# A change to a kernel

A Trainium2 kernel in raw Bass. Each change is traced through the code before it is run; then its result is given, and at the end why.

## The inputs

From the reference program:

~~~python
D_MODEL = 1024
BATCH = 1
SEQ = 2048
DEPTH = 1
DEC_BATCH = 8
DEC_SEQ = 1
PAST_LEN = 16384
PAGE_SIZE = 128
HEAD_DIM = 128
RET_HEADS = 4
RET_W = RET_HEADS * HEAD_DIM
MLA_HEADS = 4
MLA_NOPE = 128
MLA_ROPE = 64
MLA_V = 128
MLA_W = MLA_HEADS * MLA_V
Q_LORA = 384
KV_LORA = 256
MEM_HEADS = 4
MEM_W = MEM_HEADS * HEAD_DIM
N_MEM = 256
D_MIX = RET_W + MLA_W + MEM_W
RET_CHUNK = 128
Q_BLOCK = 128
ROPE_BASE = 10000.0
EPS = 1e-6
MLA_SCALE = (MLA_NOPE + MLA_ROPE) ** -0.5
MEM_SCALE = HEAD_DIM ** -0.5
IN_SIZES = (RET_W, RET_W, RET_W, Q_LORA, KV_LORA, MLA_ROPE, MEM_W, D_MIX)
D_IN = RET_W * 3 + Q_LORA + KV_LORA + MLA_ROPE + MEM_W + D_MIX
kernel_name = 'hybrid_retention_mla_memory_step'
_drawn_inputs = setup_inputs
def setup_inputs(seed: int = 0) -> dict:
    key = jax.random.key(seed)
    ks = jax.random.split(key, 24)
    f32 = jnp.float32
    N_PAGES = PAST_LEN // PAGE_SIZE
    n_used = DEC_BATCH * N_PAGES
    N_PHYS = n_used + n_used // 4
    nrm = lambda k, shape, scale: jax.random.normal(k, shape, f32) * scale
    gain = lambda k, shape: 1.0 + 0.02 * jax.random.normal(k, shape, f32)
    perm = jax.random.permutation(ks[6], N_PHYS)
    page_table = perm[:n_used].reshape(DEC_BATCH, N_PAGES).astype(jnp.int32)
    return {
        'x_prompt': nrm(ks[0], (BATCH, SEQ, D_MODEL), 1.0),
        'x_sample': nrm(ks[1], (DEC_BATCH, DEC_SEQ, D_MODEL), 1.0),
        'mem_prompt': nrm(ks[2], (BATCH, N_MEM, D_MODEL), 1.0),
        'cache_ckv': nrm(ks[3], (DEPTH, N_PHYS, PAGE_SIZE, KV_LORA), 1.0),
        'cache_kpe': nrm(ks[4], (DEPTH, N_PHYS, PAGE_SIZE, MLA_ROPE), 1.0),
        'page_table': page_table,
        'state_ret': nrm(ks[5], (DEPTH, DEC_BATCH, RET_HEADS, HEAD_DIM, HEAD_DIM), 0.1),
        'cache_mem_k': nrm(ks[7], (DEPTH, DEC_BATCH, N_MEM, MEM_HEADS, HEAD_DIM), 1.0),
        'cache_mem_v': nrm(ks[8], (DEPTH, DEC_BATCH, N_MEM, MEM_HEADS, HEAD_DIM), 1.0),
        'norm_g': gain(ks[9], (DEPTH, D_MODEL)),
        'w_in': nrm(ks[10], (DEPTH, D_MODEL, D_IN), D_MODEL ** -0.5),
        'ret_gn_g': gain(ks[11], (DEPTH, RET_W)),
        'mla_qnorm_g': gain(ks[12], (DEPTH, Q_LORA)),
        'w_uq': nrm(ks[13], (DEPTH, Q_LORA, MLA_HEADS, MLA_NOPE + MLA_ROPE), Q_LORA ** -0.5),
        'w_uk': nrm(ks[14], (DEPTH, KV_LORA, MLA_HEADS, MLA_NOPE), KV_LORA ** -0.5),
        'mla_kvnorm_g': gain(ks[15], (DEPTH, KV_LORA)),
        'w_uv': nrm(ks[16], (DEPTH, KV_LORA, MLA_HEADS, MLA_V), KV_LORA ** -0.5),
        'mem_norm_g': gain(ks[17], (DEPTH, D_MODEL)),
        'w_mem_kv': nrm(ks[18], (DEPTH, D_MODEL, 2 * MEM_W), D_MODEL ** -0.5),
        'w_out': nrm(ks[19], (DEPTH, D_MIX, D_MODEL), D_MIX ** -0.5),
        'final_norm_g': gain(ks[20], (D_MODEL,)),
    }
def setup_inputs(seed=0):
    import zlib
    import numpy as np
    out = dict(_drawn_inputs(seed))
    spreads = {}
    factors = {'cache_ckv': 8.0,
     'cache_kpe': 8.0,
     'ret_gn_g': 71.991,
     'mla_qnorm_g': 8.0,
     'mla_kvnorm_g': 8.994,
     'mem_norm_g': 23.714,
     'final_norm_g': 25.174,
     'cache_mem_k': 7.934,
     'cache_mem_v': 6.682}
    for name, (base, spread) in spreads.items():
        noise = np.random.default_rng([zlib.crc32(name.encode()), seed]).standard_normal(out[name].shape)
        drawn = base * np.exp(spread * noise) if base else spread * noise
        out[name] = __import__('jax').numpy.asarray(drawn.astype(out[name].dtype))
    for name, factor in factors.items():
        out[name] = (out[name] * factor).astype(out[name].dtype)
    return out
~~~

## The kernel

This version passes the check below. Parts that the changes do not touch are left out, as marked.

~~~python
from contextlib import ExitStack
import numpy as np
import concourse.bass as bass
from concourse import mybir
F32 = mybir.dt.float32
F32R = mybir.dt.float32r
I32 = mybir.dt.int32
ALU = mybir.AluOpType
ACT = mybir.ActivationFunctionType
AX_X = mybir.AxisListType.X
RMAX = bass.bass_isa.ReduceOp.max
P = 128
# ... lines 13 to 15 left out
PAST = 16384
PAGE = 128
# ... lines 18 to 31 left out
MLA_SCALE = float((HD + ROPE) ** -0.5)
MEM_SCALE = float(HD ** -0.5)
# ... lines 34 to 40 left out
class Room:
# ... lines 42 to 44 left out
    def sb(self, name, shape, dt=F32):
        return self.ctx.enter_context(self.nc.sbuf_tensor(f"{self.tag}_{name}", shape, dt))
    def ps(self, name, shape, dt=F32):
        return self.ctx.enter_context(self.nc.psum_tensor(f"{self.tag}_{name}", shape, dt))
    def sem(self, name):
        self.sems.append(self.nc.alloc_semaphore(f"{self.tag}_{name}"))
        return self.sems[-1]
# ... lines 52 to 54 left out
def linker(eng, sem):
    c = Count()
    def link(ins):
        ins.then_inc(sem, 1)
        eng.wait_ge(sem, c.up())
    link.count = c
    return link
def inverse_root(dve, link, v, r, a):
    link(dve.tensor_scalar(a.bitcast(I32), v.bitcast(I32), 1, None, ALU.logical_shift_right))
    link(dve.tensor_scalar(r.bitcast(I32), a.bitcast(I32), -1.0, float(0x5F3759DF), ALU.mult, ALU.add))
    for _ in range(3):
        link(dve.scalar_tensor_tensor(a, r, -0.5, r, ALU.mult, ALU.mult))
        link(dve.tensor_tensor(a, a, v, ALU.mult))
        link(dve.scalar_tensor_tensor(r, a, 1.5, r, ALU.add, ALU.mult))
def rms_scale(dve, link, x, square, stat, n):
    link(dve.tensor_tensor_reduce(out=square, in0=x, in1=x, scale=1.0, scalar=0.0, op0=ALU.mult, op1=ALU.add,
                                  accum_out=stat[:, 0:1]))
    link(dve.tensor_scalar(stat[:, 1:2], stat[:, 0:1], 1.0 / n, EPS, ALU.mult, ALU.add))
    inverse_root(dve, link, stat[:, 1:2], stat[:, 2:3], stat[:, 3:4])
def memory_keys_values(nc, t):
    with ExitStack() as ctx:
# ... lines 76 to 90 left out
        with nc.Block() as block:
            @block.sync
            def _(sp):
# ... lines 94 to 107 left out
            def _(dve):
                link = linker(dve, chain)
# ... lines 110 to 118 left out
            def _(act):
# ... lines 120 to 126 left out
            def _(pe):
# ... lines 128 to 169 left out
def project(nc, t):
    with ExitStack() as ctx:
# ... lines 172 to 179 left out
        with ExitStack() as ctx2:
# ... lines 181 to 198 left out
            with nc.Block() as block:
                @block.sync
                def _(sp):
# ... lines 202 to 210 left out
                def _(pool):
# ... lines 212 to 216 left out
                def _(dve):
                    link = linker(dve, chain)
# ... lines 219 to 223 left out
                    for g in range(GROUPS_X):
                        j = g % 2
                        dve.wait_ge(sum_ok, QUAD * (g + 1))
                        link(dve.tensor_scalar(stat[:, j, 0, :], total[:, QUAD * g:QUAD * (g + 1)], 1.0 / D, EPS,
                                               ALU.mult, ALU.add))
                        inverse_root(dve, link, stat[:, j, 0, :], stat[:, j, 1, :], stat[:, j, 2, :])
# ... lines 230 to 245 left out
                def _(act):
# ... lines 247 to 263 left out
                def _(pe):
# ... lines 265 to 295 left out
        with nc.Block() as block:
            @block.gpsimd
            def _(pool):
# ... lines 299 to 303 left out
            def _(sp):
# ... lines 305 to 343 left out
            def _(act):
# ... lines 345 to 374 left out
            def _(dve):
# ... lines 376 to 381 left out
                def rotate(n):
# ... lines 383 to 401 left out
                    dve.tensor_tensor(turned[:, y % 2, :, :], by_cos[:, :, :], by_sin[:, :, :], ALU.add).then_inc(turned_ok, 1)
# ... lines 403 to 422 left out
            def _(pe):
                for s, (kind, c0, w) in enumerate(STRIPES):
                    j = s % 2
                    pe.wait_ge(w_lo, s + 1)
                    for n in range(first_tile[s], first_tile[s + 1]):
# ... lines 428 to 431 left out
                        for k in range(KD):
                            for x, wt in ((xh, wh), (xh, wl), (xl, wh)):
                                flags = dict(start=(k == 0 and x is xh and wt is wh), stop=(k == KD - 1 and x is xl))
# ... lines 435 to 443 left out
                    for k in range(KD):
                        for x, wt in ((sh, wh), (sh, wl), (sl, wh)):
                            mm = pe.matmul(ps_row[:, j, 0:w], x[:, k, :], wt[:, j, k, 0:w],
                                           start=(k == 0 and x is sh and wt is wh), stop=(k == KD - 1 and x is sl))
# ... lines 448 to 450 left out
        self.sem = sem
# ... lines 452 to 458 left out
NORM = ("squares", "root", "norm")
TASKS = ("cqT", "ckvT", "qpe", "qnT", "knT", "val", "qaT", "qbT")
def prompt_latent_attention(nc, t):
    with ExitStack() as ctx:
# ... lines 463 to 538 left out
        with nc.Block() as block:
            @block.sync
            def _(sp):
# ... lines 542 to 577 left out
            def _(dve):
                link = linker(dve, chain)
# ... lines 580 to 590 left out
                def squares(b):
# ... lines 592 to 594 left out
                    for n, (x, w) in enumerate(((cq, QL), (ckv, KVL))):
                        link(dve.tensor_tensor_reduce(out=square[:, 0:w], in0=x, in1=x, scale=1.0, scalar=0.0, op0=ALU.mult,
                                                      op1=ALU.add, accum_out=stat[:, n:n + 1]))
                        link(dve.tensor_scalar(stat[:, 2 + n:3 + n], stat[:, n:n + 1], 1.0 / w, EPS, ALU.mult, ALU.add))
                def norm(b):
# ... lines 600 to 610 left out
                    link(dve.tensor_tensor(kpe[:, j, :], k_cos[:, :], k_sin[:, :], ALU.add))
                    link(dve.tensor_copy(k_parts[:, 0, :], kpe[:, j, :]))
                    dve.tensor_tensor(k_parts[:, 1, :], kpe[:, j, :], k_parts[:, 0, :], ALU.subtract).then_inc(normed, 1)
                def scores(u):
# ... lines 615 to 618 left out
                    for n, (c, w) in enumerate(chunks(u)):
# ... lines 620 to 622 left out
                        dve.tensor_tensor_reduce(out=row[:, s, c * P:(c + w) * P], in0=ps_s[:, (first_chunk[u] + n) % 3, 0:w * P],
                                                 in1=m, scale=1.0, scalar=-3.0e38, op0=ALU.add, op1=ALU.max,
# ... lines 625 to 628 left out
                def normalise(u):
                    s = u % ROWS
                    n = (u // HEADS + 1) * P
                    dve.wait_ge(exp_ok, u + 1)
                    link(dve.reciprocal(soft[:, s, 3:4], soft[:, s, 2:3]))
                    dve.tensor_scalar(row[:, s, 0:n], row[:, s, 0:n], soft[:, s, 3:4], None, ALU.mult).then_inc(row_ok, 1)
                def values(u):
                    if u + 2 < units:
                        normalise(u + 2)
                def task(k, b):
                    j = b % 2
                    if k == "qpe":
# ... lines 641 to 645 left out
                        link(dve.tensor_tensor(q_rot[:, :, :], q_cos[:, :, :], q_sin[:, :, :], ALU.add))
# ... lines 647 to 658 left out
                for what, n in order():
                    if what == "squares":
                        squares(n)
                    elif what == "root":
                        inverse_root(dve, link, stat[:, 2:4], stat[:, 4:6], stat[:, 6:8])
# ... lines 664 to 669 left out
                    elif what == "turn":
                        if n == 0:
                            normalise(0)
                            normalise(1)
# ... lines 674 to 676 left out
            def _(act):
# ... lines 678 to 734 left out
            def _(pe):
# ... lines 736 to 831 left out
def merge(nc, t):
    with ExitStack() as ctx:
# ... lines 834 to 865 left out
        with nc.Block() as block:
            @block.sync
            def _(sp):
# ... lines 869 to 912 left out
            def _(dve):
                for m in (gated_ok, lo_ok, h_ok, y_ok):
                    m.start(dve)
                STEPS = 2 + 11
# ... lines 917 to 925 left out
                def rows(b, i, j, w):
                    n = Count(b * STEPS)
                    def link(ins):
                        ins.then_inc(chain, 1)
                        dve.wait_ge(chain, n.up())
# ... lines 931 to 933 left out
                    dve.tensor_tensor(h[0:w, :], ps[0:w, j, :], x[0:w, j, :], ALU.add).then_inc(h_ok.sem, 1)
                    dve.wait_ge(h_ok.sem, h_ok.of(b))
                    dve.wait_ge(y_out[j], (i + 1) * 16)
                    link(dve.tensor_tensor_reduce(out=y[0:w, j, :], in0=h[0:w, :], in1=h[0:w, :], scale=1.0, scalar=0.0,
                                                  op0=ALU.mult, op1=ALU.add, accum_out=stat[0:w, 0:1]))
                    link(dve.tensor_scalar(stat[0:w, 1:2], stat[0:w, 0:1], 1.0 / D, EPS, ALU.mult, ALU.add))
                    inverse_root(dve, link, stat[0:w, 1:2], stat[0:w, 2:3], stat[0:w, 3:4])
# ... lines 941 to 959 left out
            def _(act):
# ... lines 961 to 990 left out
            def _(pe):
# ... lines 992 to 997 left out
                def body(b, i, j, w, first=False):
# ... lines 999 to 1002 left out
                    for c in range(JC):
                        if first and c % 2 == 0:
                            pe.wait_ge(w_ok, c // 2 + 1)
                        for a, wt in ((hi, wh), (hi, wl), (lo, wh)):
                            for n in range(2):
                                mm = pe.matmul(ps[0:w, j, n * 512:(n + 1) * 512], a[:, c, :], wt[:, c, n * 512:(n + 1) * 512],
                                               start=(c == 0 and a is hi and wt is wh), stop=(c == JC - 1 and a is lo))
# ... lines 1010 to 1016 left out
GP = 16
TPP = PAGE * GP // P
STEPS = DEC * PAST // (PAGE * GP)
# ... lines 1020 to 1025 left out
PER_SET = STEPS // SETS
# ... lines 1027 to 1030 left out
STRIDE = STEPS // BLOCKS
PIECES = ((0, 4), (4, 8), (8, 10))
def sample_attention_and_retention(nc, t):
    with ExitStack() as ctx:
        r = Room(nc, ctx, "sa")
        pages = r.sb("pages", [STEPS, GP], I32)
        pages_f = r.sb("pages_f", [STEPS, GP])
        pagesT = r.sb("pagesT", [GP, STEPS])
        spread = r.sb("spread", [GP, P])
        sub = r.sb("sub", [P, 1])
        index = r.sb("index", [P, STEPS], I32)
# ... lines 1042 to 1071 left out
         p_ps, p_ok, pv_ps, acc_ok, fin_dve, fin_pe, fin_act, out) = [
            r.sem(n) for n in ("consts acc_clear acc_in q_clear q_ok chain pages_ok index_ps index_ok t_ok s_ps low_ok exp_ok "
                               "p_ps p_ok pv_ps acc_ok fin_dve fin_pe fin_act out").split()]
        nat_in = [r.sem(f"nat_in{k}") for k in range(DEEP)]
        ckv_rows = t["cache_ckv"].rearrange("a n (s t) c -> (a n s) (t c)", s=SUB)
        kpe_rows = t["cache_kpe"].rearrange("a n (s t) c -> (a n s) (t c)", s=SUB)
        CONSTS = 7 + SETS + 3 * QUADS
        m = Room(nc, ctx, "rm")
        z = m.sb("z", [P, 2, 3 * W3])
        mq = m.sb("mq", [P, 2, HEADS, P])
        mkT = m.sb("mkT", [P, HEADS, NMEM])
        mv = m.sb("mv", [P, 2, W3])
        mask = m.sb("mask", [P, HEADS, P])
        gain = m.sb("gain", [P, HEADS])
        qT = m.sb("qT", [P, HEADS, P])
        kT = m.sb("kT", [P, HEADS, P])
        scT = m.sb("scT", [P, HEADS, P])
        state = m.sb("state", [P, HEADS, HD])
        stats = m.sb("stats", [P, HEADS, 6])
        mean_var = m.sb("mean_var", [P, HEADS, 2])
        var = m.sb("var", [P, HEADS])
        root = m.sb("root", [P, HEADS])
        tmp = m.sb("tmp", [P, HEADS])
        shift = m.sb("shift", [P, HEADS])
        normed = m.sb("normed", [P, HEADS, HD])
        bias = m.sb("bias", [P, HEADS])
        m_total = m.sb("total", [P, HEADS])
        m_inv = m.sb("inv", [P, HEADS])
        m_probs = m.sb("probs", [P, HEADS, NMEM])
        probsT = m.sb("probsT", [P, HEADS, 2, P])
        cat_r = m.sb("cat_r", [P, HEADS, P])
        cat_m = m.sb("cat_m", [P, HEADS, P])
        bank_a = m.ps("bank_a", [P, HEADS, P])
        bank_b = m.ps("bank_b", [P, HEADS, P])
        bank_m = m.ps("bank_m", [P, HEADS, NMEM])
        bank_c = bank_m[:, 0:2, :].rearrange("p a (c q) -> p (a c) q", c=2)
        (m_consts, qT_ps, kT_ps, mem_ps, st_ps, sc_ps, out_ps, pT_ps, pv_ps_m, rT_ps, qT_ok, kT_ok,
         bias_ok, exp_ok_m, scT_ok, inv_ok, pn_ok, state_ok, root_ok, pT_ok, cat_m_ok, normed_ok, cat_r_ok, state_out) = [
# ... lines 1110 to 1115 stand in the diff
        M_CONSTS = 5
        def begun(g, after):
            b, rest = divmod(g - after, STRIDE)
            return b if rest == 0 and 0 <= b < BLOCKS else None
        with nc.Block() as block:
            @block.sync
            def _(sp):
                for u in range(SETS):
                    sp.dma_start(pages[u * PER_SET:(u + 1) * PER_SET, :].rearrange("s (i k) -> s i k", i=QUADS),
                                 t["page_table"][u * QUADS:(u + 1) * QUADS, :].rearrange("i (s k) -> s i k", k=PAGES_SEEN))\
                      .then_inc(consts, 16)
                for to, of in ((spread[:, :], t["c_spread"]), (sub[:, :], t["c_sub"]), (ident[:, :], t["c_ident"]),
                               (fold[:, :, :].rearrange("p u n -> p (u n)"), t["c_fold"]),
                               (pull[:, :, :].rearrange("p i n -> p (i n)"), t["c_pull"]),
                               (low[:, 0, :], t["s_low"]),
                               (w_uv[:, :, :], t["w_uv"].rearrange("a (c p) h d -> p (a c) (h d)", p=P))):
                    sp.dma_start(to, of).then_inc(consts, 16)
                for i in range(QUADS):
                    for s in range(3):
                        sp.dma_start(q_in[i * QR:(i + 1) * QR, s, :, :],
                                     t["s_q"][:, s * HEADS * DEC:(s + 1) * HEADS * DEC].rearrange("(k c) n -> c k n", c=QR))\
                          .then_inc(consts, 16)
                sp.wait_ge(acc_clear, 1)
                for i in range(QUADS):
                    new = t["s_acc"].rearrange("a (u i n) -> a i u n", i=QUADS, n=VW)[:, i, :, :]
                    sp.dma_start(acc[i * HEADS:(i + 1) * HEADS, :, :], new.to_broadcast([HEADS, SETS, VW])).then_inc(acc_in, 16)
                for to, of in ((mkT[:, :, :].rearrange("p h m -> p (h m)"), t["s_mkT"]),
                               (mv[:, :, :], t["s_mv"].rearrange("(b p) n -> p b n", p=P)),
                               (mask[:, :, :].rearrange("p h q -> p (h q)"), t["c_ret_mask"]),
                               (state[:, :, :].rearrange("p h d -> p (h d)"), t["c_zero"])):
                    sp.dma_start(to, of).then_inc(m_consts, 16)
                sp.dma_start(gain[:, :], t["ret_gn_g"].rearrange("a (h d) -> d (a h)", d=HD), allow_slow_non_contiguous=True)\
                  .then_inc(m_consts, 16)
                def load(b):
                    if b >= 2:
                        sp.wait_ge(out_ps, b - 1)
                        sp.wait_ge(st_ps, b - 1)
                        sp.wait_ge(mem_ps, b - 1)
                        sp.wait_ge(qT_ps, b - 1)
                        sp.wait_ge(kT_ps, b - 1)
                    j, rows = b % 2, slice(b * P, (b + 1) * P)
                    sp.dma_start(z[:, j, :], t["s_zn"][rows, 0:3 * W3]).then_inc(z_in[j], 16)
                    sp.dma_start(mq[:, j, :, :], t["s_zt"][0:W3, rows].rearrange("(h p) q -> p h q", p=P)).then_inc(z_in[j], 16)
                def store(b):
                    sp.wait_ge(cat_m_ok, b + 1)
                    sp.dma_start(t["s_cat"][b, :, 2 * W3:], cat_m[:, :, :].rearrange("p h q -> p (h q)")).then_inc(cat_m_out, 16)
                    sp.wait_ge(cat_r_ok, b + 1)
                    sp.dma_start(t["s_cat"][b, :, 0:W3], cat_r[:, :, :].rearrange("p h q -> p (h q)")).then_inc(cat_r_out, 16)
                load(0)
                load(1)
                for b in range(BLOCKS):
                    if b + 2 < BLOCKS:
                        load(b + 2)
                    store(b)
                sp.wait_ge(state_ok, BLOCKS)
                sp.dma_start(t["new_ret_p"].rearrange("a b h d e -> d (a b h) e"), state[:, :, :]).then_inc(state_out, 16)
                sp.wait_ge(state_out, 16)
                sp.wait_ge(cat_m_out, 16 * BLOCKS)
                sp.wait_ge(cat_r_out, 16 * BLOCKS)
                sp.wait_ge(fin_dve, 5)
                sp.dma_start(t["s_cats"][:, HEADS * DEC:2 * HEADS * DEC], cats[:, :, :].rearrange("p h b -> p (h b)")).then_inc(out, 16)
# ... lines 1177 to 1184 stand in the diff
                    pool.indirect_dma_start(out=nat[:, g % DEEP, :, :].rearrange("p t c -> p (t c)"), out_offset=None,
                                            in_=ckv_rows, in_offset=where).then_inc(nat_in[g % DEEP], 16)
                    pool.indirect_dma_start(out=kp[:, g % DEEP, :, :].rearrange("p t c -> p (t c)"), out_offset=None,
                                            in_=kpe_rows, in_offset=where).then_inc(nat_in[g % DEEP], 16)
            @block.vector
            def _(dve):
                link = linker(dve, chain)
                dve.memset(acc[:, :, :].rearrange("p b n -> p (b n)"), 0.0).then_inc(acc_clear, 1)
                dve.memset(q32[:, :, :, :].rearrange("p u c n -> p (u c n)"), 0.0).then_inc(q_clear, 1)
                dve.memset(ps_o[:, :], 0.0)
                dve.memset(none[:, :], 0.0)
                dve.wait_ge(consts, 16 * CONSTS)
                dve.tensor_copy(pages_f[:, :], pages[:, :]).then_inc(pages_ok, 1)
                dve.wait_ge(q_clear, 1)
                for u in range(SETS):
                    for i in range(QUADS):
                        b = u * QUADS + i
                        part = slice(i * QR, (i + 1) * QR)
                        last = dve.tensor_copy(q32[part, u, :, i * HEADS:(i + 1) * HEADS],
                                               q_in[part, :, :, :].rearrange("p s k (h b) -> p (s k) h b", b=DEC)[:, :, :, b])
                last.then_inc(q_ok, 1)
                dve.wait_ge(index_ps, 1)
                dve.tensor_copy(pagesT[:, :], ps_s[0:GP, 0, 0:STEPS]).then_inc(pages_ok, 1)
                dve.wait_ge(index_ps, 2)
                dve.tensor_scalar(index[:, :], ps_s[:, 1, 0:STEPS], float(SUB), sub[:, :], ALU.mult, ALU.add).then_inc(index_ok, 1)
                dve.wait_ge(acc_in, 16 * QUADS)
                def turn(g, n):
                    k, s = g % DEEP, g % 2
                    a, z = PIECES[n]
                    if n == 0:
                        dve.wait_ge(nat_in[k], 32 * (g // DEEP + 1))
                        if g >= 2:
                            dve.wait_ge(s_ps, g - 1)
                    of = nat[:, k, :, a * QR:z * QR] if n < 2 else kp[:, k, :, :]
                    dve.transpose(turned[:, s, a:z, :, :].rearrange("p c x q -> p x c q"),
                                  of.rearrange("p x (c q) -> p x c q", q=QR)).then_inc(t_ok, 1)
                def new_low(g):
                    u, s = g // PER_SET, g % 2
                    dve.wait_ge(s_ps, g + 1)
                    if g >= 1:
                        dve.wait_ge(low_ok, g)
                    dve.tensor_tensor_reduce(out=negated[:, :], in0=ps_s[:, s, 0:TQ * QR], in1=none[:, :], scale=-1.0,
                                             scalar=low[:, s, u:u + 1], op0=ALU.add, op1=ALU.min,
                                             accum_out=low[:, 1 - s, u:u + 1]).then_inc(low_ok, 1)
                def add_up(g):
                    u, s = g // PER_SET, g % 2
                    dve.wait_ge(exp_ok, g + 1)
                    if g >= 1:
                        dve.wait_ge(acc_ok, g)
                    dve.scalar_tensor_tensor(acc[:, u, KVL:KVL + 1], acc[:, u, KVL:KVL + 1], ratio[:, s:s + 1], total[:, s:s + 1],
                                             ALU.mult, ALU.add)
                    dve.wait_ge(pv_ps, g + 1)
                    dve.scalar_tensor_tensor(acc[:, u, 0:KVL], acc[:, u, 0:KVL], ratio[:, s:s + 1], ps_o[:, 0:KVL],
                                             ALU.mult, ALU.add).then_inc(acc_ok, 1)
                def memory_top(b):
                    dve.wait_ge(mem_ps, b + 1)
                    if b >= 1:
                        dve.wait_ge(exp_ok_m, b)
                    dve.tensor_reduce(bias[:, :], bank_m[:, :, :], AX_X, ALU.min).then_inc(bias_ok, 1)
                def mask_scores(b):
                    dve.wait_ge(sc_ps, b + 1)
                    dve.tensor_tensor(scT[:, :, :], bank_a[:, :, :], mask[:, :, :], ALU.mult).then_inc(scT_ok, 1)
                def invert_total(b):
                    dve.wait_ge(exp_ok_m, b + 1)
                    if b >= 1:
                        dve.wait_ge(pn_ok, b)
                    dve.reciprocal(m_inv[:, :], m_total[:, :]).then_inc(inv_ok, 1)
                def new_state(b):
                    dve.wait_ge(out_ps, b + 1)
                    dve.wait_ge(st_ps, b + 1)
                    for h in range(HEADS):
# ... lines 1256 to 1261 stand in the diff
                    for h in range(HEADS):
                        last = dve.bn_aggr(mean_var[:, h, :], stats[:, h, :])
                    link(last)
                    link(dve.tensor_scalar(var[:, :], mean_var[:, :, 1], EPS, None, ALU.add))
# ... lines 1266 to 1274 stand in the diff
                        turn(g, 0)
                    if 1 <= g <= STEPS:
                        new_low(g - 1)
                    if begun(g, 2) is not None:
                        invert_total(begun(g, 2))
                    if g < STEPS:
                        turn(g, 1)
                    if g >= 2:
                        add_up(g - 2)
                    if begun(g, 1) is not None:
                        memory_top(begun(g, 1))
                    if begun(g, 2) is not None:
                        mask_scores(begun(g, 2))
                    if begun(g, 3) is not None:
                        new_state(begun(g, 3))
                        head_statistics(begun(g, 3))
                    if g < STEPS:
                        turn(g, 2)
                    if begun(g, 3) is not None:
                        head_roots(begun(g, 3))
                dve.wait_ge(acc_ok, STEPS)
                dve.tensor_copy(last_low[:, :], low[:, 0, :]).then_inc(fin_dve, 1)
                dve.wait_ge(fin_pe, 1)
                lowT = ps_s[0:SETS, 0, 0:P]
                link(dve.tensor_reduce(lowest[:, :], lowT.rearrange("u (j n) -> u n j", j=QUADS), AX_X, ALU.min))
                dve.tensor_tensor(below[:, :, :], lowest[:, :].unsqueeze(1).to_broadcast([SETS, QUADS, QR]),
                                  lowT.rearrange("u (j n) -> u j n", j=QUADS), ALU.subtract).then_inc(fin_dve, 1)
                dve.wait_ge(fin_pe, 2)
                link(dve.tensor_copy(weight[:, :], ps_s[:, 1, 0:SETS]))
                dve.tensor_tensor(acc[:, :, :], acc[:, :, :], weight[:, :].unsqueeze(2).to_broadcast([P, SETS, VW]), ALU.mult)\
                   .then_inc(fin_dve, 1)
                dve.wait_ge(fin_pe, 3)
                folded = bank_a[0:DEC * HEADS, :, :].rearrange("p h q -> p (h q)")
                link(dve.reciprocal(inv[:, :], folded[:, KVL:KVL + 1]))
                dve.tensor_scalar(lat[:, :], folded[:, 0:KVL], inv[:, :], None, ALU.mult).then_inc(fin_dve, 1)
                dve.wait_ge(fin_pe, 4)
                dve.tensor_copy(latT[:, :, :, :].rearrange("p c b h -> p (c b h)"), ps_p[:, 0:2 * DEC * HEADS]).then_inc(fin_act, 1)
                dve.wait_ge(fin_pe, 5)
                dve.tensor_copy(cats[:, :, :].rearrange("p h b -> p (h b)"), ps_s[:, 0, 0:HEADS * DEC]).then_inc(fin_dve, 1)
            @block.scalar
            def _(act):
# ... lines 1316 to 1354 left out
                        last = act.activation(m_probs[:, h, :], m_probs[:, h, :], ACT.Copy, scale=m_inv[:, h:h + 1])
                    last.then_inc(pn_ok, 1)
                def memory_turned(b, n):
                    act.wait_ge(pT_ps, 2 * b + n + 1)
                    if b >= 1:
                        act.wait_ge(pv_ps_m, b)
                    act.copy(probsT[:, 2 * n:2 * n + 2, :, :].rearrange("p h m q -> p (h m q)"),
                             bank_m[:, 2:4, :].rearrange("p h m -> p (h m)")).then_inc(pT_ok, 1)
                def memory_out(b):
                    act.wait_ge(pv_ps_m, b + 1)
                    if b >= 1:
                        act.wait_ge(cat_m_out, 16 * b)
                    act.copy(cat_m[:, :, :], bank_a[:, :, :]).then_inc(cat_m_ok, 1)
                def normalise(b):
                    act.wait_ge(root_ok, b + 1)
                    if b >= 1:
                        act.wait_ge(rT_ps, b)
                    for h in range(HEADS):
                        last = act.activation(normed[:, h, :], bank_c[:, h, :], ACT.Identity, bias=shift[:, h:h + 1],
                                              scale=root[:, h:h + 1])
                    last.then_inc(normed_ok, 1)
                def retention_out(b):
                    act.wait_ge(rT_ps, b + 1)
                    if b >= 1:
                        act.wait_ge(cat_r_out, 16 * b)
                    for h in range(HEADS):
                        last = act.activation(cat_r[:, h, :], bank_b[:, h, :], ACT.Copy, scale=gain[:, h:h + 1])
                    last.then_inc(cat_r_ok, 1)
                act.wait_ge(m_consts, 16 * M_CONSTS)
                for g in range(STEPS + 2):
                    if 1 <= g <= STEPS:
                        exp(g - 1)
                    if begun(g, 1) is not None:
                        queries(begun(g, 1))
                        keys(begun(g, 1))
                    if begun(g, 2) is not None:
                        memory_share(begun(g, 2))
                    if begun(g, 3) is not None:
# ... lines 1393 to 1406 stand in the diff
            def _(pe):
                pe.wait_ge(consts, 16 * CONSTS)
                pe.wait_ge(pages_ok, 1)
                pe.transpose(ps_s[0:GP, 0, 0:STEPS], pages_f[:, :], ident[0:STEPS, 0:STEPS]).then_inc(index_ps, 1)
                pe.wait_ge(pages_ok, 2)
                pe.matmul(ps_s[:, 1, 0:STEPS], spread[:, :], pagesT[:, :], start=True, stop=True).then_inc(index_ps, 1)
                pe.wait_ge(index_ok, 1)
                pe.wait_ge(q_ok, 1)
                def scores(g, n):
                    u, s = g // PER_SET, g % 2
                    a, z = PIECES[n]
                    pe.wait_ge(t_ok, 3 * g + n + 1)
                    if n == 0 and g >= 2:
                        pe.wait_ge(exp_ok, g - 1)
                    for c in range(a, z):
                        for j in range(QUADS):
                            mm = pe.matmul(ps_s[j * QR:(j + 1) * QR, s, 0:TQ * QR], q32[:, u, c, :],
                                           turned[:, s, c, j * TQ:(j + 1) * TQ, :].rearrange("p x q -> p (x q)"),
                                           start=(c == 0), stop=(c == CH - 1))
                    if n == len(PIECES) - 1:
                        mm.then_inc(s_ps, 1)
                def pull_probs(g):
                    s = g % 2
                    pe.wait_ge(exp_ok, g + 1)
                    if g >= 1:
                        pe.wait_ge(p_ok, g)
                    for x in range(TQ):
                        for i in range(QUADS):
                            mm = pe.matmul(ps_p[i * QR:(i + 1) * QR, x * QUADS * ROWS_Q:(x + 1) * QUADS * ROWS_Q],
                                           probs[:, s, x * QR:(x + 1) * QR], pull[:, i, :], start=True, stop=True)
                    mm.then_inc(p_ps, 1)
                def values(g):
                    s = g % 2
                    pe.wait_ge(p_ok, g + 1)
                    if g >= 1:
                        pe.wait_ge(acc_ok, g)
                    for x in range(TQ):
# ... lines 1444 to 1447 left out
                def turn_queries_keys(b):
                    pe.wait_ge(z_in[b % 2], (b // 2 + 1) * 32)
                    if b >= 1:
                        pe.wait_ge(cat_m_ok, b)
                        pe.wait_ge(cat_r_ok, b)
                    for h in range(HEADS):
                        mm = pe.transpose(bank_a[:, h, :], z[:, b % 2, h * HD:(h + 1) * HD], ident[:, :])
                    mm.then_inc(qT_ps, 1)
                    for h in range(HEADS):
                        mm = pe.transpose(bank_b[:, h, :], z[:, b % 2, W3 + h * HD:W3 + (h + 1) * HD], ident[:, :])
                    mm.then_inc(kT_ps, 1)
# ... lines 1459 to 1477 left out
                def retention_values(b):
                    pe.wait_ge(scT_ok, b + 1)
                    pe.wait_ge(exp_ok_m, b + 1)
                    if b >= 1:
                        pe.wait_ge(state_ok, b)
                    for h in range(HEADS):
                        pe.matmul(bank_c[:, h, :], scT[:, h, :], z[:, b % 2, 2 * W3 + h * HD:2 * W3 + (h + 1) * HD],
                                  start=True, stop=False)
                        mm = pe.matmul(bank_c[:, h, :], qT[:, h, :], state[:, h, :], start=False, stop=True)
                    mm.then_inc(out_ps, 1)
                def turn_memory(b, n):
                    pe.wait_ge(pn_ok, b + 1)
                    if n == 1:
                        pe.wait_ge(pT_ok, 2 * b + 1)
                    halves = bank_m[:, 2:4, :].rearrange("p h (m q) -> p h m q", m=2)
                    for h in range(2):
                        for x in range(2):
                            mm = pe.transpose(halves[:, h, x, :], m_probs[:, 2 * n + h, x * P:(x + 1) * P], ident[:, :])
                    mm.then_inc(pT_ps, 1)
                def memory_values(b):
                    pe.wait_ge(pT_ok, 2 * b + 2)
                    for h in range(HEADS):
                        for n in range(2):
                            mm = pe.matmul(bank_a[:, h, :], mv[:, n, h * HD:(h + 1) * HD], probsT[:, h, n, :],
                                           start=(n == 0), stop=(n == 1))
                    mm.then_inc(pv_ps_m, 1)
                def turn_retention(b):
                    pe.wait_ge(normed_ok, b + 1)
                    pe.wait_ge(state_ok, b + 1)
                    for h in range(HEADS):
                        mm = pe.transpose(bank_b[:, h, :], normed[:, h, :], ident[:, :])
                    mm.then_inc(rT_ps, 1)
                pe.wait_ge(m_consts, 16 * M_CONSTS)
                for g in range(STEPS + 2):
                    if g < STEPS:
                        scores(g, 0)
                    if 1 <= g <= STEPS:
# ... lines 1515 to 1522 stand in the diff
                        turn_memory(begun(g, 3), 1)
                    if g < STEPS:
# ... lines 1525 to 1532 stand in the diff
                        turn_memory(begun(g, 2), 0)
# ... lines 1534 to 1540 stand in the diff
                pe.transpose(ps_s[:, 1, 0:SETS], share[:, :, :].rearrange("u j n -> u (j n)"), ident[0:SETS, 0:SETS])\
                  .then_inc(fin_pe, 1)
                pe.wait_ge(fin_dve, 3)
                for u in range(SETS):
                    mm = pe.matmul(bank_a[0:DEC * HEADS, :, :].rearrange("p h q -> p (h q)")[:, 0:VW], fold[:, u, :], acc[:, u, :], start=(u == 0), stop=(u == SETS - 1))
                mm.then_inc(fin_pe, 1)
                pe.wait_ge(fin_dve, 4)
                for c in range(2):
                    mm = pe.transpose(ps_p[:, c * DEC * HEADS:(c + 1) * DEC * HEADS], lat[:, c * P:(c + 1) * P],
                                      ident[0:DEC * HEADS, 0:DEC * HEADS])
                mm.then_inc(fin_pe, 1)
                pe.wait_ge(fin_act, 2)
                for h in range(HEADS):
                    for c in range(2):
                        mm = pe.matmul(ps_s[:, 0, h * DEC:(h + 1) * DEC], w_uv[:, c, h * HD:(h + 1) * HD], latT[:, c, :, h],
                                       start=(c == 0), stop=(c == 1))
                mm.then_inc(fin_pe, 1)
MT = NMEM // P
def sample_prepare(nc, t):
    with ExitStack() as ctx:
        r = Room(nc, ctx, "sp")
        zs = r.sb("zs", [DEC, D_IN])
        rot = r.sb("rot", [DEC, 2 * HD + 2 * ROPE])
        ident = r.sb("ident", [P, P])
        pick = r.sb("pick", [P, HEADS, P])
        one_row = r.sb("one_row", [DEC, DEC, P])
        gains = r.sb("gains", [DEC, QL + KVL])
        w_uq = r.sb("w_uq", [P, 3, HEADS * (HD + ROPE)])
        w_uk = r.sb("w_uk", [P, 2, HEADS, HD])
        state = r.sb("state", [P, DEC, HEADS, HD])
        gn = r.sb("gn", [HEADS * DEC, HD])
        mem_k = r.sb("mem_k", [P, DEC, MT, W3])
        mem_v = r.sb("mem_v", [P, DEC, MT, W3])
        square = r.sb("square", [P, QL])
        stat = r.sb("stat", [P, 8])
        cqn = r.sb("cqn", [DEC, QL])
        ckvx = r.sb("ckvx", [DEC, VW])
        kpx = r.sb("kpx", [DEC, 2, ROPE])
# ... lines 1579 to 1598 left out
        mean_var = r.sb("mean_var", [HEADS * DEC, 2])
# ... lines 1600 to 1608 left out
        G = [float(1.0 - 2.0 ** (-5.0 - h)) for h in range(HEADS)]
        with nc.Block() as block:
            @block.sync
            def _(sp):
# ... lines 1613 to 1645 left out
            def _(dve):
                link = linker(dve, chain)
# ... lines 1648 to 1651 left out
                def rotate(x, h, d, c, s, out_view):
# ... lines 1653 to 1659 left out
                    return dve.tensor_tensor(out_view, cos[:, 0:h, 0:d], sin[:, 0:h, 0:d], ALU.add)
# ... lines 1661 to 1666 left out
                for n, (x, w) in enumerate(((cq, QL), (ckv, KVL))):
                    link(dve.tensor_tensor_reduce(out=square[0:DEC, 0:w], in0=x, in1=x, scale=1.0, scalar=0.0, op0=ALU.mult,
                                                  op1=ALU.add, accum_out=stat[0:DEC, n:n + 1]))
                    link(dve.tensor_scalar(stat[0:DEC, 2 + n:3 + n], stat[0:DEC, n:n + 1], 1.0 / w, EPS, ALU.mult, ALU.add))
                inverse_root(dve, link, stat[0:DEC, 2:4], stat[0:DEC, 4:6], stat[0:DEC, 6:8])
# ... lines 1672 to 1678 left out
                link(dve.tensor_scalar(qk[:, HEADS:, :], qk[:, HEADS:, :], float(HD ** -0.5), None, ALU.mult))
# ... lines 1680 to 1711 left out
                hand(dve.tensor_reduce(low0[:, :], kept[:, :, :], AX_X, ALU.add))
                dve.wait_ge(st_in, 16)
                for b in range(DEC):
                    dve.wait_ge(pe_go, 7 + b)
                    for h in range(HEADS):
                        last = dve.scalar_tensor_tensor(state[:, b, h, :], state[:, b, h, :], G[h],
                                                        bank[4 + b % 2][:, h * HD:(h + 1) * HD], ALU.mult, ALU.add)
# ... lines 1719 to 1723 left out
                link(dve.bn_aggr(mean_var[:, :], bn[:, :]))
                link(dve.tensor_scalar(stat[0:w, 0:1], mean_var[:, 1:2], EPS, None, ALU.add))
                inverse_root(dve, link, stat[0:w, 0:1], stat[0:w, 1:2], stat[0:w, 2:3])
                link(dve.tensor_scalar(ret_n[:, :], bank[0][0:w, 0:HD], mean_var[:, 0:1], stat[0:w, 1:2], ALU.subtract, ALU.mult))
                hand(dve.tensor_tensor(ret_g[:, :], ret_n[:, :], gn[:, :], ALU.mult))
                dve.wait_ge(mk_in, 16)
                for b in range(DEC):
# ... lines 1731 to 1735 left out
                    link(dve.tensor_reduce(sm[:, :, b, :], kq[:, :, :].rearrange("p m (h d) -> p m h d", h=HEADS), AX_X, ALU.add))
# ... lines 1737 to 1744 left out
            def _(act):
# ... lines 1746 to 1756 left out
            def _(pe):
# ... lines 1758 to 1836 left out
def shape_tables():
# ... lines 1838 to 1849 left out
    mask = g[None, :, None] ** (-float(P)) * (i[:, None, None] <= i[None, None, :])
# ... lines 1851 to 1891 left out
def kernel(**inputs):
# ... lines 1893 to 1899 left out
    return tuple(r.results[0][name] for name, _ in OUTPUTS)
~~~

## The check

Each version is built for the chip and then run in the instruction-level simulator with its race detector on. The run must end, and the outputs must be finite and agree with the reference within bounds. A version can fail by a data race, a semaphore race, a deadlock, NaN or inf, wrong values, a read of memory that it has not written, or a refusal by the build. The simulator fills memory that was never written with NaN and refuses most reads of bytes that still belong to an earlier tile.

## Change 1, to the kernel above

~~~diff
--- before.py
+++ after.py
@@ -1110,6 +1110,7 @@
             m.sem(n) for n in ("consts qT_ps kT_ps mem_ps st_ps sc_ps out_ps pT_ps pv_ps rT_ps qT_ok kT_ok "
                                "bias_ok exp_ok scT_ok inv_ok pn_ok state_ok root_ok pT_ok cat_m_ok normed_ok cat_r_ok "
                                "state_out").split()]
+        guess_ok, newton = m.sem("guess_ok"), m.sem("newton")
         z_in = [m.sem(f"z_in{j}") for j in range(2)]
         cat_r_out, cat_m_out = m.sem("cat_r_out"), m.sem("cat_m_out")
         S_DEC = [float(np.float32((1.0 - 2.0 ** (-5.0 - h)) ** P)) for h in range(HEADS)]
@@ -1177,8 +1178,22 @@
                 sp.wait_ge(out, 16)
             @block.gpsimd
             def _(pool):
+                link = linker(pool, newton)
+                def roots(b):
+                    pool.wait_ge(guess_ok, b + 1)
+                    for _ in range(3):
+                        link(pool.tensor_tensor(tmp[:, :], root[:, :], root[:, :], ALU.mult))
+                        link(pool.tensor_tensor(tmp[:, :], tmp[:, :], var[:, :], ALU.mult))
+                        link(pool.tensor_scalar(tmp[:, :], tmp[:, :], -0.5, 1.5, ALU.mult, ALU.add))
+                        link(pool.tensor_tensor(root[:, :], root[:, :], tmp[:, :], ALU.mult))
+                    link(pool.tensor_tensor(shift[:, :], mean_var[:, :, 0], root[:, :], ALU.mult))
+                    pool.tensor_scalar(shift[:, :], shift[:, :], -1.0, None, ALU.mult).then_inc(root_ok, 1)
                 pool.wait_ge(index_ok, 1)
-                for g in range(STEPS):
+                for g in range(STEPS + 4):
+                    if begun(g, 7) is not None:
+                        roots(begun(g, 7))
+                    if g >= STEPS:
+                        continue
                     if g >= DEEP:
                         pool.wait_ge(pv_ps, g - DEEP + 1)
                     where = bass.IndirectOffsetOnAxis(ap=index[:, g:g + 1], axis=0)
@@ -1256,6 +1271,8 @@
                         last = dve.scalar_tensor_tensor(state[:, h, :], state[:, h, :], S_DEC[h], bank_b[:, h, :], ALU.mult, ALU.add)
                     last.then_inc(state_ok, 1)
                 def head_statistics(b):
+                    if b >= 1:
+                        dve.wait_ge(root_ok, b)
                     for h in range(HEADS):
                         last = dve.bn_stats(stats[:, h, :], bank_c[:, h, :])
                     link(last)
@@ -1266,9 +1283,9 @@
                 def head_roots(b):
                     if b >= 1:
                         dve.wait_ge(normed_ok, b)
-                    inverse_root(dve, link, var[:, :], root[:, :], tmp[:, :])
-                    dve.scalar_tensor_tensor(shift[:, :], mean_var[:, :, 0], -1.0, root[:, :], ALU.mult, ALU.mult)\
-                       .then_inc(root_ok, 1)
+                    link(dve.tensor_scalar(tmp.bitcast(I32)[:, :], var.bitcast(I32)[:, :], 1, None, ALU.logical_shift_right))
+                    dve.tensor_scalar(root.bitcast(I32)[:, :], tmp.bitcast(I32)[:, :], -1.0, float(0x5F3759DF), ALU.mult, ALU.add)\
+                       .then_inc(guess_ok, 1)
                 dve.wait_ge(m_consts, 16 * M_CONSTS)
                 for g in range(STEPS + 2):
                     if g < STEPS:
@@ -1393,14 +1410,15 @@
                         memory_turned(begun(g, 3), 0)
                     if begun(g, 4) is not None:
                         memory_out(begun(g, 4))
-                        retention_out(begun(g, 4))
+                        normalise(begun(g, 4))
                     if 1 <= g <= STEPS:
                         copy_probs(g - 1)
                     if begun(g, 1) is not None:
                         memory_exp(begun(g, 1))
                     if begun(g, 3) is not None:
                         memory_turned(begun(g, 3), 1)
-                        normalise(begun(g, 3))
+                    if begun(g, 4) is not None:
+                        retention_out(begun(g, 4))
                 act.wait_ge(fin_dve, 2)
                 act.activation(share[:, :, :], below[:, :, :], ACT.Exp, scale=1.0).then_inc(fin_act, 1)
             @block.tensor
@@ -1515,8 +1533,6 @@
                         pull_probs(g - 1)
                     if g < STEPS:
                         scores(g, 1)
-                    if begun(g, 0) is not None:
-                        turn_queries_keys(begun(g, 0))
                     if begun(g, 1) is not None:
                         add_to_state(begun(g, 1))
                     if begun(g, 3) is not None:
@@ -1525,8 +1541,11 @@
                         scores(g, 2)
                     if 1 <= g <= STEPS:
                         values(g - 1)
+                    if begun(g, 4) is not None:
+                        turn_retention(begun(g, 4))
                     if begun(g, 0) is not None:
                         memory_scores(begun(g, 0))
+                        turn_queries_keys(begun(g, 0))
                     if begun(g, 1) is not None:
                         retention_scores(begun(g, 1))
                     if begun(g, 2) is not None:
@@ -1534,7 +1553,6 @@
                         retention_values(begun(g, 2))
                     if begun(g, 3) is not None:
                         memory_values(begun(g, 3))
-                        turn_retention(begun(g, 3))
                 pe.wait_ge(fin_dve, 1)
                 pe.transpose(ps_s[0:SETS, 0, 0:P], last_low[:, :], ident[:, :]).then_inc(fin_pe, 1)
                 pe.wait_ge(fin_act, 1)
~~~

### Trace

1. The hunks, in order.
- Semaphores `guess_ok` and `newton` are added.
- Pool gets `roots(b)` on `tmp`, `root`, `var`, `mean_var` and `shift`; its loop grows to STEPS+4, and it now raises `root_ok`.
- `head_statistics` first waits on `root_ok >= b`.
- `head_roots` keeps only the integer guess and raises `guess_ok`.
- ACT: `normalise` moves from offset 3 to offset 4, before `copy_probs`; `retention_out` moves to the end of offset 4.
- PE: `turn_queries_keys` moves from between scores 1 and 2 to after `memory_scores`.
- PE: `turn_retention` moves from offset 3 to offset 4, before `memory_scores`. Banks touched: `bank_a`, `bank_b`, `bank_m`/`bank_c`.

2. Loop ranges. STEPS = 8·16384/(128·16) = 64. There are 16 blocks of 128 rows, so STRIDE = 4. `begun(g, 7)` gives b=0 at g=7, b=7 at 35, b=15 at 67; `range(STEPS + 4)` ends at 67, so `roots` runs 16 times. For g=64..67, `continue` skips the gather. `begun(g, 4)` gives b=15 at g=64, inside `range(STEPS + 2)` on ACT and PE. No block is lost.

3. Arithmetic. The old iteration was a = -0.5·r·r·v, r = (a+1.5)·r. The new one is tmp = r²·v, then -0.5·tmp+1.5, then root·tmp, three times. It is the same Newton step apart from rounding. `shift` is (mean·root)·-1, as before. The guess uses the same shift and magic constant on int32 views. It calls `bitcast` on `tmp` itself, where the old helper was handed `tmp[:, :]`; the printed lines do not show the tensor's method, so no finding rests on it.

4. Are the Pool operations legal and ordered? All operands are fp32 [128,4] in SBUF, and `mean_var[:, :, 0]` only strides along the free dimension. The Trainium skill's GPSIMD page forbids PSUM operands, and none appears. It also says that a following Pool instruction is not a barrier between cores. Each dependent pair here has `ins.then_inc(sem, 1)` and `eng.wait_ge(sem, c.up())`: 13 links per block, with `newton` reaching 208 at the end. The last multiply carries `root_ok` and follows a linked write of `shift`.

5. Can Pool see half-written inputs? `var` is written under `link`, and `link(last)` covers the final `bn_aggr`; VectorE is strict FIFO. The guess write carries `guess_ok`, and Pool opens with `pool.wait_ge(guess_ok, b + 1)`. The DVE guess reads `tmp` after the linked shift. Closed.

6. Reuse in block b=1, DVE g=7. `head_statistics(1)` waits `root_ok >= 1`, raised after Pool's last read of `mean_var` and `var` for block 0. `head_roots(1)` waits `normed_ok >= 1`, so ACT has finished with `root` and `shift` before the guess overwrites `root`. Pool overwrites `shift` only after `guess_ok >= 2`, which follows that wait. At b=15 the values are `root_ok >= 15`, `normed_ok >= 15`, then `guess_ok` 16. Ordered.

7. Could Pool's position starve ACT? `roots(b)` stands before gather 4b+7, so gather 4b+6 must first pass `pv_ps >= 4b+7-DEEP`. DEEP's value is left out. With DEEP 4 this is `pv_ps >= 4b+3`, from `values(4b+2)` at PE step 4b+3. That needs `copy_probs(4b+2)` at ACT step 4b+3, before `normalise(b)` at 4b+4. With DEEP 3 it would need `copy_probs(4b+3)`, which now stands after `normalise(b)`: a cycle. The offset 7 = 3+4 fits DEEP = 4, but no printed line fixes it. A larger DEEP is safe for this wait.

8. The opposite direction: can waiting for the guess block a gather that DVE needs first? The guess is issued at DVE step 4b+3. Gathers through 4b+6 already precede `roots(b)`. At b=0, gathers 0 to 6 are out before the wait. At b=15 all gathers through 63 precede it. No cycle.

9. PE and ACT at g=4 (b=0 finishing, b=1 starting). ACT does `exp(3)`, `memory_out(0)`, `normalise(0)` (needs `root_ok` 1), `copy_probs(3)`, `retention_out(0)`. PE does `pull_probs(3)`, scores, `values(3)` (needs `p_ok` 4), `turn_retention(0)` (needs `normed_ok` 1), `memory_scores(1)`, `turn_queries_keys(1)` (needs `cat_m_ok` 1 and `cat_r_ok` 1). `retention_out(0)` needs only `rT_ps` 1, raised before PE blocks on `cat_r_ok`. The chain unwinds. At g=64, `turn_retention(15)` pairs with the same ACT calls, and no new block begins.

10. Does `memory_scores(1)` overwrite `bank_c` while it is still read? `bank_c` is the first bank of `bank_m`. ACT now reads it at step 4, but PE passes `pe.wait_ge(normed_ok, b + 1)` in `turn_retention(0)` before `memory_scores(1)`. That also follows `bn_stats`, through guess, root and normalise. The second bank was freed by `pT_ok >= 2b+2` in `memory_values`. Closed for both banks.

11. `bank_b`. `turn_retention(b)` waits `state_ok >= b+1`, after DVE's state read. `turn_queries_keys(b+1)` waits `cat_r_ok`, after ACT's read. `bank_a` is guarded by `cat_m_ok`. In the tail, the fold into `bank_a` follows `fin_act`, which follows ACT's whole loop. No bank conflict appears.

12. The waits that went with the moved call. `turn_queries_keys(b)` contains `pe.wait_ge(z_in[b % 2], (b // 2 + 1) * 32)`. Formerly it preceded `memory_scores(b)`, covering the `mq` load; now `memory_scores` stands first. Does `memory_scores` hold its own `z_in` wait? Its body lies in lines left out. If not, block 0 would read `mq` with nothing ordering it against the DMA, a data race. `m_consts` covers `mkT`, not `mq`. The question remains open and is the main risk.

13. SP loads. `load(b+2)` waits `mem_ps`, `qT_ps`, `kT_ps`, `out_ps` and `st_ps` at b+1, so swapping the two PE calls cannot free `z` or `mq` early. At b=0 all five come by PE step 2 without any store, so SP does not join a cycle. Stores need `cat_m_ok` and `cat_r_ok`, raised at ACT step 4. Closed.

14. Weighing. The printed lines show no certain fault: the Newton buffers, PSUM handoffs and loop ends are ordered. The riskiest new access is `memory_scores(b+1)` writing `bank_c` after the delayed `normalise`; `pe.wait_ge(normed_ok, b + 1)` closes it. Two left-out facts remain: a `z_in` wait inside `memory_scores` (a data race without it) and DEEP of at least 4 (deadlock below that). The forecast is a pass, held back mainly by the first.

Verdict before the run: it passes the check (chance of passing: 66 in 100).

### Result

The version passed the check. It also gave the right result on a Trainium2 chip.

## Why change 1 passed

A near version deadlocked:

~~~text
DeadlockException: Deadlock detected!
simulate(): machine quiescent with 15 timeline(s) still parked — deadlock:
  The program has branches, so an instruction said to be still to come may never run.
  Core 0: ACT is stuck at I-12399 (EventSemaphore, just before kernel.py:1390): rm_root_ok (Sem143) is 15 and must be >= 16. Everything found on this core that adds to it has ru
~~~

From that version to this one:

~~~diff
--- before.py
+++ after.py
@@ -1190,5 +1190,5 @@
                     pool.tensor_scalar(shift[:, :], shift[:, :], -1.0, None, ALU.mult).then_inc(root_ok, 1)
                 pool.wait_ge(index_ok, 1)
-                for g in range(STEPS + 3):
+                for g in range(STEPS + 4):
                     if begun(g, 7) is not None:
                         roots(begun(g, 7))
~~~

The rule comes from the code: each engine's loop must run long enough for its offset to serve every block. `begun(g, 7)` returns block 15 only at g = 4·15 + 7 = 67, past the 64 gathers. `for g in range(STEPS + 4):` ends exactly at 67, and `if g >= STEPS:` with `continue` keeps the four extra trips from issuing gathers. Pool therefore raises `root_ok` 16 times.

The near version has `range(STEPS + 3)`. It ends at g = 66, so `roots` runs for blocks 0 to 14 and `root_ok` stops at 15. On ACT, `normalise(15)` executes `act.wait_ge(root_ok, b + 1)` with 16. That matches the message: `rm_root_ok (Sem143) is 15 and must be >= 16`, with ACT stuck. PE then likely parks on `p_ok` in `values(63)`, because ACT calls `copy_probs(63)` only after `normalise(15)`, and SP on `cat_r_ok`.

Elsewhere, Pool's dependent steps each wait on `newton`. `head_statistics` waits for `root_ok` before `mean_var` and `var` are rewritten. `turn_retention` waits on `normed_ok` before `memory_scores` reuses the bank behind `bank_c`. The gathers that Pool must pass before `roots` depend on DEEP, which is not printed; the run shows that its value suffices.

The trace in hindsight. Step 2 decided it: it counted the last trip, g = 67, and 16 runs of `roots`, which is the count the near version misses by one. Recounted: 13 links per block and 208 in all hold, and so does the DEEP arithmetic of step 7. Steps 7 and 12 rested on left-out lines, DEEP and the body of `memory_scores`. The result settles that DEEP does not cause the deadlock, and that the race detector found nothing unordered in the early `mq` read; which wait covers it stays unprinted.

To carry over. When work moves to another engine at a later pipeline offset, compute the trip at which the last block falls due, check that this engine's loop reaches it, and compare the total increments with the consumer's last wait.
